# A change to a kernel

A Trainium2 kernel in raw Bass. Each change is traced through the code before it is run; then its result is given, and at the end why.

## The inputs

From the reference program:

~~~python
D_MODEL = 2048
BATCH = 1
SEQ = 256
DEPTH = 2
GRID_W = 64
CTX_LEN = 256
N_MIXERS = 2
EPS = 1e-6
GLA_HEADS = 4
GLA_KEY_DIM = D_MODEL // 2
GLA_VAL_DIM = D_MODEL
GLA_DK = GLA_KEY_DIM // GLA_HEADS
GLA_DV = GLA_VAL_DIM // GLA_HEADS
GLA_GATE_RANK = 16
GLA_GATE_NORM = 16.0
GLA_CHUNK = 64
GLA_IN_DIM = 2 * GLA_KEY_DIM + 2 * GLA_VAL_DIM
DIFF_HEAD_DIM = 128
DIFF_HEADS = D_MODEL // (2 * DIFF_HEAD_DIM)
DIFF_VAL_DIM = 2 * DIFF_HEAD_DIM
DIFF_WIDTH = DIFF_HEADS * DIFF_VAL_DIM
DIFF_IN_DIM = 4 * DIFF_WIDTH
Q_BLOCK = 128
ROPE_BASE = 10000.0
kernel_name = "hybrid_gla_diffattn_prefix_dit"
_drawn_inputs = setup_inputs
def setup_inputs(seed: int = 0) -> dict:
    key = jax.random.key(seed)
    ks = jax.random.split(key, 24)
    n_a = (DEPTH + N_MIXERS - 1) // N_MIXERS
    n_b = DEPTH // N_MIXERS
    nrm = jax.random.normal
    f32 = jnp.float32
    D = D_MODEL
    return {
        "x": nrm(ks[0], (BATCH, SEQ, D), f32),
        "c": nrm(ks[1], (BATCH, D), f32),
        "ctx": nrm(ks[2], (BATCH, CTX_LEN, D), f32),
        "c_ctx": nrm(ks[3], (D,), f32),
        "norm_w": 1.0 + 0.02 * nrm(ks[4], (DEPTH, D), f32),
        "ada_w": nrm(ks[5], (DEPTH, D, 3 * D), f32) * D ** -0.5,
        "ada_b": 0.02 * nrm(ks[6], (DEPTH, 3 * D), f32),
        "gla_w_in": nrm(ks[7], (n_a, D, GLA_IN_DIM), f32) * D ** -0.5,
        "gla_gate_a1": nrm(ks[8], (n_a, 2, D, GLA_GATE_RANK), f32) * D ** -0.5,
        "gla_gate_a2": nrm(ks[9], (n_a, 2, GLA_GATE_RANK, GLA_KEY_DIM), f32) * GLA_GATE_RANK ** -0.5,
        "gla_gate_b": 0.1 * nrm(ks[10], (n_a, 2, GLA_KEY_DIM), f32),
        "gla_gn_w": 1.0 + 0.02 * nrm(ks[11], (n_a, GLA_DV), f32),
        "gla_w_out": nrm(ks[12], (n_a, GLA_VAL_DIM, D), f32) * GLA_VAL_DIM ** -0.5,
        "diff_w_in": nrm(ks[13], (n_b, D, DIFF_IN_DIM), f32) * D ** -0.5,
        "diff_qn_w": 1.0 + 0.02 * nrm(ks[14], (n_b, 2, DIFF_HEAD_DIM), f32),
        "diff_kn_w": 1.0 + 0.02 * nrm(ks[15], (n_b, 2, DIFF_HEAD_DIM), f32),
        "diff_lam": 0.1 * nrm(ks[16], (n_b, 4, DIFF_HEAD_DIM), f32),
        "diff_subln_w": 1.0 + 0.02 * nrm(ks[17], (n_b, DIFF_VAL_DIM), f32),
        "diff_w_out": nrm(ks[18], (n_b, DIFF_WIDTH, D), f32) * DIFF_WIDTH ** -0.5,
    }
def setup_inputs(seed=0):
    import zlib
    import numpy as np
    out = dict(_drawn_inputs(seed))
    spreads = {}
    factors = {'norm_w': 3.164,
     'gla_gn_w': 5.721,
     'diff_qn_w': 8.0,
     'diff_kn_w': 8.0,
     'diff_subln_w': 8.0}
    for name, (base, spread) in spreads.items():
        noise = np.random.default_rng([zlib.crc32(name.encode()), seed]).standard_normal(out[name].shape)
        drawn = base * np.exp(spread * noise) if base else spread * noise
        out[name] = __import__('jax').numpy.asarray(drawn.astype(out[name].dtype))
    for name, factor in factors.items():
        out[name] = (out[name] * factor).astype(out[name].dtype)
    return out
~~~

## The kernel

This version passes the check below. Parts that the changes do not touch are left out, as marked.

~~~python
import math
from contextlib import ExitStack
import numpy as np
import concourse.bass as bass
from concourse import mybir
F32 = mybir.dt.float32
F32R = mybir.dt.float32r
I32 = mybir.dt.int32
ACT = mybir.ActivationFunctionType
ALU = mybir.AluOpType
AX = mybir.AxisListType
P = 128
D = 2048
NT = 4
TOK = NT * P
X0, X1, C0, C1 = range(NT)
NK = D // P
CW = 512
PAIRS = NK // 2
RING = 4
EPS = 1e-6
GRID_W = 64
ROPE_BASE = 10000.0
G_HEADS, G_DK, G_DV, G_RANK = 4, 256, 512, 16
# ... lines 25 to 33 left out
HALF_COLS = D // 2
HALVES = 8
WEIGHS = HALVES * NK
GATE0, SHIFT1, SCALE1, GATE1 = range(4)
def weigh_places():
    at_ = []
    for h in range(G_HEADS):
        c = 3 * h
        if h > 0:
            at_ += [(c, 5, 1 if h < 3 else 2), (c, 6, 1), (c, 7, 1), (c + 1, 0, 1), (c + 1, 1, 1)]
        at_ += [(c + 1, 3, 1), (c + 1, 7, 2), (c + 2, 0, 1), (c + 2, 1, 1), (c + 2, 3, 1)]
        if h < G_HEADS - 1:
            at_ += [(c + 2, 6, 2 if h < 2 else 1), (c + 3, 0, 1)]
            at_ += [(c + 3, 1, 1)] if h < 2 else []
            at_ += [(c + 3, 3, 3)]
        if h == 0:
            at_ += [(c + 3, 4, 2), (c + 3, 5, 1)]
    at_ += [(OUT0, 3, 4), (OUT0, 5, 2), (OUT0, 6, 1), (OUT0, 7, 2), (OUT0 + 1, 0, 1), (OUT0 + 1, 1, 1)]
    for c in (OUT0 + 1, OUT0 + 2):
        at_ += [(c, 3, 1), (c, 4, 2), (c, 5, 2), (c, 6, 2), (c, 7, 2), (c + 1, 0, 1), (c + 1, 1, 1)]
    at_ += [(OUT0 + 3, 3, 1), (OUT0 + 3, 4, 2), (OUT0 + 3, 5, 1)]
    for h in range(1, A_HEADS - 1):
        c = DIFF + 2 * h
        at_ += [(c, 1, 1), (c, 7, 2), (c + 1, 0, 2), (c + 1, 1, 1)]
    return at_
def weigh_table():
    table = []
    for c, p, n in weigh_places():
        at_ = c * PAIRS + p
        for _ in range(n):
            m = len(table)
            if m < WEIGHS and not (m and m % NK == 0 and at_ < table[-1] + 2) and (m < 6 * NK or c > DIFF):
                table.append(at_)
    assert len(table) == WEIGHS and table[6 * NK - 1] <= (OUT0 + 3) * PAIRS + 6
    return table
WEIGH_AT = weigh_table()
SUM_AT = [WEIGH_AT[NK * i + NK - 1] - 2 for i in range(HALVES)]
SUM_OUT = [n + 4 for n in SUM_AT]
COLUMNS_AT = {SUM_AT[3] + 4: 1, SUM_AT[5] + 2: 2}
# ... lines 73 to 75 left out
GROUPS = ((0, 4, 0, 8), (4, 4, 8, 16), (8, 4, 16, 24), (12, 2, 24, 28), (14, 2, 28, 32))
# ... lines 77 to 86 left out
def quad_landed(n):
    slot, _ = startup_slot(n)
    return 16 * sum(8 // GROUPS[group_of(m)][1] for m in range(n + 1) if startup_slot(m)[0] == slot)
# ... lines 90 to 92 left out
def landed(c, p):
    return 16 * (2 * sum(pieces(i) for i in range(c)) + pieces(c) * (p // RING + 1))
# ... lines 95 to 107 left out
BANKS1 = DIFF + 3 * A_HEADS // 2
V_C, V_CCTX, V_NORM, V_GATEB, V_GN, V_LAM, V_SUB, V_ROWS = 0, 16, 32, 64, 80, 84, 88, 90
class Steps:
    def __init__(self, eng, sem):
        self.eng, self.sem, self.n = eng, sem, 0
    def step(self, ins):
        ins.then_inc(self.sem, 1)
        self.n += 1
    def wait(self):
        self.eng.wait_ge(self.sem, self.n)
def build(nc, io, out):
    with ExitStack() as ctx:
        def sb(name, shape, dt=F32):
            return ctx.enter_context(nc.sbuf_tensor(name, shape, dt))
        def sem(name):
            return ctx.enter_context(nc.semaphore(name))
        hi = sb("acts_hi", [P, NK, TOK], F32R)
        lo = sb("acts_lo", [P, NK, TOK], F32R)
        w_hi = sb("w_hi", [P, RING, 2, CW], F32R)
        w_lo = sb("w_lo", [P, RING, 2, CW], F32R)
        a1 = sb("a1", [P, NK + 1, 2, 2, G_RANK], F32R)
        raw = sb("w_raw", [P, RING, 2, CW])
        ada_w = sb("ada_w", [P, 2, 4, CW])
        ada_rows = sb("ada_rows", [P, CW])
        gate_sums = sb("gate_sums", [P, CW])
        u_at = -(-nc.sbuf_base // 32) * 32
        u = sb("u", [P, NT, D])
        work_at = -(-nc.sbuf_base // 32) * 32
        work = sb("work", [P, 10752])
        ident = sb("ident_sb", [P, P])
        ones = sb("ones", [P, P])
# ... lines 139 to 146 stand in the diff
        sel = sb("sel_sb", [P, 12 + 33])
        mod = sb("mod", [P, 4, NK, 2])
        d1m = sb("d1m", [P, NT, P])
        d2m = sb("d2m", [P, NT, P])
        g_tot = sb("g_tot", [P, NT])
        stat = sb("stat", [P, 4, 8])
        x1_sq = sb("x1_sq", [P, NT, 4])
        smx = sb("softmax_stat", [P, 4, 4])
        lam = sb("lam", [P, 8])
        def view(at, *shape):
            n = int(np.prod(shape))
            v = work[:, at:at + n]
            if len(shape) == 1:
                return v
            names = "abcd"[:len(shape)]
            kw = {names[i]: shape[i] for i in range(1, len(shape))}
            return v.rearrange(f"p ({' '.join(names)}) -> p {' '.join(names)}", **kw)
        xT = view(0, NK, TOK)
        a1_raw = work[0:2 * NK, NT * D:NT * D + P * G_RANK].rearrange("e (p r) -> e p r", r=G_RANK)
        raw_quads = raw[:].rearrange("p r j n -> p (r j) n")
        u_quads = u[:].rearrange("p t (j n) -> p t j n", n=CW)
        quad_slot = [ada_w[:, 0], ada_w[:, 1], raw_quads[:, 4:8]] + [u_quads[:, t] for t in range(NT)]
        quad_slot.append(raw_quads[:, 0:4])
        vec1 = view(10240, P)
        vec2 = view(10368, P)
        lam_pr = view(10496, 2)
        qkT = view(0, 4, TOK)
        v_sb = view(2048, NT, CW)
        bcum = view(4096, 4, TOK)
        silu_g = view(4096, NT, CW)
        t0 = 6144
        ln_t = view(t0, 4, TOK)
        qh = view(t0, TOK)
        kb = view(t0 + 512, TOK)
        q2 = view(t0 + 1024, TOK)
        k2 = view(t0 + 1536, TOK)
# ... lines 183 to 193 left out
        x1T = view(0, NK, TOK)
        gate_row = view(NK * TOK, 2, CW)
# ... lines 196 to 200 left out
        kT_hi = nc.alloc_sbuf_tensor_at("kT_hi", [P, 2, TOK], F32R, offset=work_at + 4 * 5888)
        qT_hi = nc.alloc_sbuf_tensor_at("qT_hi", [P, 2, 2 * P], F32R, offset=work_at + 4 * 6912)
        kT_lo = a1[:].rearrange("p k d a r -> p (k d a r)")[:, 0:2 * TOK].rearrange("p (m t) -> p m t", m=2)
# ... lines 204 to 220 left out
        bank = [ctx.enter_context(nc.psum_tensor(f"bank{i}", [P, CW], F32)) for i in range(8)]
        def x1_bank(k):
            return bank[(4, 5, 6, 4)[k % 4] if k < 12 else (4, 5, 7, 4)[k % 4]]
        vec_in, const_in, a1_in, a2_in = (sem(n) for n in ("vec_in", "const_in", "a1_in", "a2_in"))
# ... lines 225 to 240 left out
        half_sum, half_out = sem("half_sum"), sem("half_out")
# ... lines 242 to 257 left out
        def moved(k):
            if k in ACT_TILES:
                return xT_act, ACT_TILES.index(k) + 1
            return xT_dve, k + 1 - sum(i < k for i in ACT_TILES)
# ... lines 262 to 265 left out
        a1_hi_ok, a1_ok, z_ok, zT_ok = (sem(n) for n in ("a1_hi_ok", "a1_ok", "z_ok", "zT_ok"))
        logit_ok = sem("logit_ok")
        logit_out = sem("logit_out")
# ... lines 269 to 277 left out
        u_ok = sem("u_ok")
# ... lines 279 to 305 left out
        def _(sp):
# ... lines 307 to 309 left out
            def startup_quad(n):
# ... lines 311 to 313 left out
                elif 7 <= n < 11:
                    sp.wait_ge(xt_ok, NK)
                elif 11 <= n < 13:
                    sp.wait_ge(ada_used, n - 6)
                elif n >= 13:
                    sp.wait_ge(ada_used, n - 5)
                first, count, begin, _ = GROUPS[group_of(n)]
                i, cols = n - begin, slice(first * P, (first + count) * P)
# ... lines 322 to 325 left out
            def modulation_tile(m):
# ... lines 327 to 332 left out
                first = part * D + i % 2 * HALF_COLS
                sp.dma_start(ada_tile[:, m % 2], io["ada_w"][layer][k * P:(k + 1) * P, first:first + HALF_COLS])\
# ... lines 335 to 352 left out
            def load_pair(c, p, parts):
                moves = parts(p)
                sp.wait_ge(w_split, c * PAIRS + (p + 1))
                for dst, src in moves:
                    sp.dma_start(dst, src).then_inc(raw_in[p % RING], 16)
            def side_by_side(w, first, second):
                n = CW // 2
                def parts(p):
                    slot = raw[:, p % RING]
                    return [(slot[:, :, n:CW], w[:, 2 * p:2 * p + 2, bass.ds(second, n)]),
                            (slot[:, :, 0:n], w[:, 2 * p:2 * p + 2, bass.ds(first, n)])]
                return parts
            def one_range(w, first):
                def parts(p):
                    return [(raw[:, p % RING], w[:, 2 * p:2 * p + 2, bass.ds(first, CW)])]
                return parts
            def load_chunk(c, parts, following):
                for p in range(PAIRS):
                    if p < RING:
                        if c > 0:
                            load_pair(c, p + RING, parts)
                    elif following is not None:
                        load_pair(c + 1, p - RING, following)
                    for m in range(WEIGHS):
                        if c * PAIRS + p == (6 if m < 2 else WEIGH_AT[m - 2]):
                            modulation_tile(m)
            wg = io["gla_w_in"][0].rearrange("(k p) n -> p k n", p=P)
            wo = io["gla_w_out"][0].rearrange("(k p) n -> p k n", p=P)
            wd = io["diff_w_in"][0].rearrange("(k p) n -> p k n", p=P)
            w1 = io["diff_w_out"][0].rearrange("(k p) n -> p k n", p=P)
            key0, val0, gate0 = 1024, 2048, 4096
            def q_and_k(h):
                return side_by_side(wg, h * G_DK, h * G_DK + key0)
            def gla_head(h, following):
                if h > 0:
                    sp.wait_ge(logit_ok, h * 4)
# ... lines 389 to 396 stand in the diff
                v, g = one_range(wg, h * G_DV + val0), one_range(wg, h * G_DV + gate0)
                load_chunk(c, q_and_k(h), v)
                load_chunk(c + 1, v, g)
                load_chunk(c + 2, g, following)
            def out0(j, following):
                load_chunk(j + OUT0, one_range(wo, j * CW), following)
            def k_and_v(h):
                return side_by_side(wd, h * A_DV + D, h * A_DV + 2 * D)
            def attention_head(h, following):
                c = h * 2 + DIFF
                q_and_g = side_by_side(wd, h * A_DV, h * A_DV + 3 * D)
                load_chunk(c, k_and_v(h), q_and_g)
                load_chunk(c + 1, q_and_g, following)
            def first_chunk(g):
                first, count, begin, end = GROUPS[g]
                split_at = end if count == 2 else end - 1 if g == 0 else end - 2
                for n in range(begin, split_at):
                    startup_quad(n)
                if g < 2:
                    sp.wait_ge(ada_used, 4 if g == 0 else 7)
                load_pair(0, first // 2, q_and_k(0))
                if count == 4:
                    for n in range(split_at, end):
                        startup_quad(n)
                    load_pair(0, first // 2 + 1, q_and_k(0))
            for g in range(STARTS):
                first_chunk(g)
            gla_head(0, q_and_k(1))
            for h in range(1, G_HEADS - 1):
                gla_head(h, q_and_k(h + 1))
            gla_head(G_HEADS - 1, one_range(wo, 0))
# ... lines 428 to 434 left out
            def out1(i):
                def parts(p):
                    j, kp = out1_pair(i * PAIRS + p)
# ... lines 438 to 451 left out
        def _(act):
# ... lines 453 to 455 left out
            def split(c, p):
                act.wait_ge(raw_in[p % RING], landed(c, p))
                act.wait_ge(pair_done, c * PAIRS + (p + 1))
                act.activation(w_hi[:, p % RING], raw[:, p % RING], ACT.Copy).then_inc(w_hi_ok, 1)
                for i in BY_ACT:
                    if SUM_OUT[i] == c * PAIRS + p:
# ... lines 462 to 486 left out
            act.dma_start(work[0:2 * NK, NT * D:NT * D + P * G_RANK],
# ... lines 488 to 494 left out
            def group_rows(g):
# ... lines 496 to 499 left out
                act.activation(ada_rows[:, 0:count * P], bank[6 + g % 2][:, 0:count * P], ACT.Copy).then_inc(row_ok, 1)
            def first_highs(g):
                first, count, _, _ = GROUPS[g]
                for k in range(first, first + count):
                    act.wait_ge(hf_ok, k + 1)
                    act.activation(hi[:, k, :], xT[:, k], ACT.Copy).then_inc(hi_ok, 1)
            def half_rows(i):
# ... lines 507 to 509 left out
                act.activation(ada_rows[:], bank[7][:], ACT.Copy).then_inc(half_out, 1)
            rsqrt(1, NT)
            for k in ACT_TILES:
                act.wait_ge(xt_ok, k + 1)
                act.activation(xT[:, k], bank[k % 6][:], ACT.Copy).then_inc(xT_act, 1)
# ... lines 515 to 517 left out
            act.activation(a1[:, NK].rearrange("p d a r -> p (d a r)"), ones[:, 0:4 * G_RANK], ACT.Copy)
            act.activation(a1[:, 0:NK, :, 0],
                           bank[5][:].rearrange("p (r d k) -> p k d r", r=G_RANK, d=2), ACT.Copy).then_inc(a1_hi_ok, 1)
            for g, (first, count, _, _) in enumerate(GROUPS):
                if count == 4:
                    split(0, first // 2)
                group_rows(g)
                first_highs(g)
                split(0, (first + count) // 2 - 1)
            def decays(h, n):
                b = bcum[:, n, :]
                act.wait_ge(d_ok, h * 4 + (n + 1))
                st.step(act.activation(k2, q2, ACT.Exp, scale=-1.0 / G_NORM))
                act.activation(qh, b, ACT.Exp, scale=1.0 / G_NORM)
                act.activation(kb, kb, ACT.Exp, scale=-1.0 / G_NORM)
                act.activation(q1, q1, ACT.Exp, scale=1.0 / G_NORM)
                act.activation(k1, k1, ACT.Exp, scale=-1.0 / G_NORM)
                last = 0 if n < 2 else P - 1
                act.activation(g_tot[:], b.rearrange("p (t s) -> p t s", s=P)[:, :, last], ACT.Exp,
                               scale=1.0 / G_NORM)
                st.wait()
                act.activation(q2, q2, ACT.Exp, scale=1.0 / G_NORM).then_inc(e_ok, 1)
            def head_columns_out(h):
                for i in range(4):
                    act.wait_ge(ut0_t, 4 * h + i + 1)
                    act.activation(uT0[:, h, i], bank[4 + i % 3][:], ACT.Copy,
                                   scale=cols1[:, V_GN + i:V_GN + i + 1]).then_inc(uT0_ok, 1)
            def high_out0(p):
                for k in (2 * p, 2 * p + 1):
                    act.wait_ge(uT0_ok, k + 1)
                    act.wait_ge(pair_done, (OUT0 - 1) * PAIRS + (p + 1 + RING))
                    act.activation(hi[:, k, :], uT0[:, k // 4, k % 4], ACT.Copy).then_inc(hi_ok, 1)
            def high_last(i):
                act.wait_ge(ut0_t, 12 + i + 1)
                act.activation(hi[:, 12 + i, :], bank[4 + i % 3][:], ACT.Copy,
                               scale=cols1[:, V_GN + i:V_GN + i + 1]).then_inc(hi_ok, 1)
            def gla_head(h, first):
                c = h * 3
                if not first:
                    splits(c, range(4, 8))
                splits(c + 1, range(0, 1))
# ... lines 559 to 564 stand in the diff
                    st.wait()
                    st.step(act.activation(ln_t[:, n], ln_t[:, n], ACT.Exp, scale=-1.0))
                    st.wait()
                    act.activation(ln_t[:, n], ln_t[:, n], ACT.Ln, bias=1.0).then_inc(ln_ok, 1)
                splits(c + 1, range(4, 6))
                decays(h, 0)
                splits(c + 1, range(6, 8))
                splits(c + 2, range(0, 2))
                decays(h, 1)
                splits(c + 2, range(2, 3))
                for t in range(NT):
                    if t == NT - 1:
                        act.wait_ge(pair_done, c * PAIRS + (2 * PAIRS + RING))
                    else:
                        act.wait_ge(acc_ok, h * 9 + (3 + t + 1))
                    act.activation(v_sb[:, t], bank[t][:], ACT.Copy).then_inc(freed[t], 1)
                splits(c + 2, range(3, 5))
                decays(h, 2)
                for t in range(NT):
                    act.wait_ge(freed[t], c + 2)
                act.activation(v_hi, v_sb, ACT.Copy).then_inc(v_hi_ok, 1)
                for p in range(5, 8):
                    split(c + 2, p)
                    if h == G_HEADS - 1:
                        high_out0(p - 5)
                decays(h, 3)
                for p in range(0, 4):
                    if p == 3:
                        for b in range(3):
                            act.wait_ge(at_ok, 3 * h + b + 1)
                            act.activation(at_hi[:, b], at[:, b], ACT.Copy).then_inc(at_hi_ok, 1)
# ... lines 596 to 598 left out
                for t in range(NT):
                    if t == NT - 1:
                        act.wait_ge(pair_done, c * PAIRS + (3 * PAIRS + RING))
# ... lines 602 to 620 left out
            def gates_out(layer, conds):
                for cond in range(conds):
                    for j in range(4):
                        row = sum_row(j, cond)
                        act.dma_start(gate_dram[layer, cond:cond + 1, j * CW:(j + 1) * CW], gate_sums[row:row + 1, :])\
# ... lines 626 to 634 left out
            act.wait_ge(half_out, 2)
# ... lines 636 to 648 left out
            def x1_columns_out(ks):
                for k in ks:
                    act.wait_ge(x1t_t, k + 1)
                    act.activation(x1T[:, k], x1_bank(k)[:], ACT.Copy).then_inc(x1T_ok, 1)
            def high1(k):
                act.wait_ge(x1s_ok, k + 1)
                for m in range(2):
                    x = slice(m * 2 * P, (m + 1) * 2 * P)
                    last = act.activation(hi[:, k, x], x1T[:, k, x], ACT.Identity, bias=mod[:, 2, k, m:m + 1])
# ... lines 658 to 675 left out
            for k in range(NK):
# ... lines 677 to 679 left out
                elif k == 4:
# ... lines 681 to 683 left out
            def softmax(h, parts=range(4)):
                for i in parts:
                    act.wait_ge(max_ok, h * 4 + (i + 1))
                    act.activation(probs[:, i // 2, i % 2], bank[4 + i][:], ACT.Exp, bias=smx[:, 0, i:i + 1],
                                   scale=A_D ** -0.5, accum_out=smx[:, 1, i:i + 1]).then_inc(p_ok, 1)
            BATCH = G_HEADS + 2
            def keys_high(h):
                for m in range(2):
                    act.wait_ge(kt_t, h * 2 + (m + 1))
                    act.activation(kT_hi[:, m], bank[4 + m][:], ACT.Copy).then_inc(kT_hi_ok, 1)
            def queries_high(h):
                act.wait_ge(qt_t, h + 1)
                act.activation(qT_hi[:].rearrange("p m n -> p (m n)"), bank[6][:], ACT.Copy).then_inc(qT_hi_ok, 1)
            def high_out1(p):
                for k in (2 * p, 2 * p + 1):
                    if p < 7:
                        act.wait_ge(u1T_ok, p + 1)
                        act.wait_ge(pair_done, (OUT1 - 1) * PAIRS + (p + 1 + RING))
                    else:
                        act.wait_ge(u1T_ok, A_HEADS)
                    act.activation(hi[:, k, 0:2 * P], uT1[:, k], ACT.Copy).then_inc(hi_ok, 1)
# ... lines 705 to 741 left out
            for h in range(1, A_HEADS):
                attention_head(h, True)
                if h == A_HEADS - 2:
                    act.wait_ge(half_out, HALVES)
# ... lines 746 to 778 left out
        def _(pe):
            def startup_quads(from_, to):
                for n in range(from_, to):
# ... lines 782 to 788 left out
                    elif i == 0 and g >= 2:
                        pe.wait_ge(ada_taken, g - 1)
                    quad = quad_slot[slot] if count == 4 else quad_slot[slot].rearrange("p j (a n) -> p (j a) n", a=2)
                    for k in range(per):
                        for m in range(2):
                            row = 32 * (2 * (k % 2) + m)
                            last = pe.matmul(bank[6 + g % 2][row:row + 32, 0:count * P], silu_p[:, per * i + k, :],
# ... lines 796 to 804 left out
            def half_sums(i):
                pe.wait_ge(weighed, NK * (i + 1))
                pe.wait_ge(half_out, i)
                pe.wait_ge(u_ok, NT * min(SUM_AT[i] // PAIRS // 3, G_HEADS))
# ... lines 809 to 812 left out
                for m in range(2 if i < 2 * GATE1 else 1):
                    for b in range(2):
                        row = 32 * (2 * m + b)
                        last = pe.matmul(bank[7][row:row + 32, :], sel[:, 13 - i % 2:45 - i % 2],
# ... lines 817 to 819 left out
            def column_sum(sums):
                pe.wait_ge(half_out, 2 * sums + 2)
                pe.wait_ge(u_ok, NT * G_HEADS)
# ... lines 823 to 826 left out
            def background(c, p):
                at_ = c * PAIRS + p
                for i in range(HALVES):
                    if SUM_AT[i] == at_:
                        half_sums(i)
                if at_ in COLUMNS_AT:
                    column_sum(COLUMNS_AT[at_])
            ALL = tuple((t, t) for t in range(NT))
            def project_pair(c, p, tiles, rows_stationary, frees=None, acts=None, halves=range(2)):
                pe.wait_ge(w_split, c * PAIRS + (p + 1 + RING))
                for j in halves:
# ... lines 838 to 840 left out
                    for t, b in tiles:
                        if k == 0 and frees is not None:
                            pe.wait_ge(freed[b], frees(b))
                        x = slice(t * P, (t + 1) * P)
# ... lines 845 to 855 left out
            def project(c, frees, rows_stationary, tiles=ALL, acts=None, after=None):
                for p in range(PAIRS):
# ... lines 858 to 868 left out
            def inverse_rms_row():
                pe.wait_ge(rs_diag, 1)
                pe.wait_ge(*moved(10))
                pe.matmul(bank[4][:], ones[:], ada_rows[:], start=True, stop=True).then_inc(rs_row_t, 1)
            def row_transposes(k0):
                for k in range(k0, k0 + 4):
                    if k > 5:
                        pe.wait_ge(*moved(k - 6))
                    for t in range(NT):
                        last = pe.transpose(bank[k % 6][:, t * P:(t + 1) * P], u[:, t, k * P:(k + 1) * P], ident[:])
                    last.then_inc(xt_ok, 1)
            def gate_weight_transposes():
                pe.wait_ge(a1_in, 16)
                pe.wait_ge(*moved(11))
                for r in range(G_RANK):
                    last = pe.transpose(bank[5][:, r * 2 * NK:(r + 1) * 2 * NK], a1_raw[:, :, r],
                                        ident[0:2 * NK, 0:2 * NK])
                last.then_inc(a1_t, 1)
            def first_pair(p, halves=range(2)):
                if p == 0:
                    pe.wait_ge(*moved(NK - 1))
                    pe.wait_ge(*moved(NK - 2))
                project_pair(0, p, ALL, False, acts=0, halves=halves)
            def gate_columns(ks):
                if ks[0] == 0:
                    pe.wait_ge(a1_ok, 1)
                    pe.wait_ge(xr_ok, NK)
                columns = a1[:].rearrange("p k d a r -> p (k d a r)")
                for k in ks:
                    w = columns[:, k * 4 * G_RANK:k * 4 * G_RANK + P]
                    pe.matmul(bank[4][:], w, hi[:, k, :], start=(k == 0), stop=False)
# ... lines 900 to 906 stand in the diff
            pe.wait_ge(cols_ok, 2)
            row_transposes(4)
            pe.wait_ge(silu_ok, 2)
            pe.wait_ge(const_in, CONSTS)
            startup_quads(0, 1)
            row_transposes(8)
            startup_quads(1, 2)
            row_transposes(12)
            startup_quads(2, 4)
            lambda_sums()
            inverse_rms_row()
            startup_quads(4, 5)
            gate_weight_transposes()
            startup_quads(5, 8)
            startup_sum(0)
            startup_quads(8, 9)
            first_pair(0)
            startup_quads(9, 13)
            first_pair(1)
            gate_columns(range(0, 4))
            startup_quads(13, 17)
            startup_sum(1)
            startup_quads(17, 18)
            first_pair(2)
            startup_quads(18, 21)
            first_pair(3)
            gate_columns(range(4, 8))
            startup_quads(21, 25)
            startup_sum(2)
            startup_quads(25, 26)
            first_pair(4)
            startup_quads(26, 28)
            first_pair(5, range(1))
            startup_sum(3)
            first_pair(5, range(1, 2))
            gate_columns(range(8, 12))
            startup_quads(28, QUADS)
            first_pair(6, range(1))
            startup_sum(4)
            first_pair(6, range(1, 2))
            gate_columns(range(12, 14))
            first_pair(7)
            gate_columns(range(14, 16))
            def gate_logits(h):
                pe.wait_ge(a2_in, h * 64 + 64)
                pe.wait_ge(uT0_ok, 4 * h)
                for n in (0, 2, 1, 3):
                    rows = slice(2 * G_RANK, 4 * G_RANK) if n < 2 else slice(0, 2 * G_RANK)
                    if n == 3:
                        pe.wait_ge(logit_out, h * 4 + 1)
                    elif n == 0:
                        pe.wait_ge(u_ok, h * NT)
                    pe.matmul(bank[4 + n % 3][:], a2[rows, (n % 2) * P:(n % 2 + 1) * P], zT[rows],
                              start=True, stop=True).then_inc(logit_ok, 1)
            def score(out_, k_part, q_part, start=False):
                return pe.matmul(out_, k_part, q_part, start=start, stop=True, skip_group_check=True)
            DIAG = {X0: (6, 0), X1: (6, 384), C0: (4, 256), C1: (5, 384)}
            def tok(v, t, n=P, at_=0):
                return v[:, t * P + at_:t * P + at_ + n]
            def unit_scores(h, n):
                pe.wait_ge(til_ok, h * 4 + (n + 1))
                if n == 0:
                    pe.wait_ge(half_out, sum(at_ < (3 * h + 1) * PAIRS + 5 for at_ in SUM_AT))
                back, first = n < 2, n == 0
                score(bank[4][:, 0:256], tok(kb, C0), qB if back else qA, first)
                score(bank[5][:, 0:256], tok(kb, C1), qA if back else qB, first)
                if back:
                    score(bank[6][:, 256:384], tok(kb, X1), tok(qh, X0), first)
                    score(bank[5][:, 256:384], tok(kb, C1), tok(qh, C0))
                else:
                    score(bank[6][:, 128:256], tok(kb, X0), tok(qh, X1))
                    score(bank[4][:, 384:512], tok(kb, C0), tok(qh, C1))
                for t in range(NT):
                    b, at_ = DIAG[t]
                    low, high = slice(0, HALF), slice(HALF, P)
                    if back:
                        score(bank[b][high, at_:at_ + HALF], k1[:, t], q1[:, t])
                        col = 256 + t * HALF
                        clears = first and t == 0
                        score(bank[7][low, col:col + HALF], tok(k2, t, HALF), tok(q2, t, HALF), clears)
                        last = score(bank[7][high, col:col + HALF], tok(k2, t, HALF, HALF), tok(q2, t, HALF, HALF),
                                     clears)
                    else:
                        score(bank[b][low, at_ + HALF:at_ + P], k1[:, t], q1[:, t])
                        score(bank[b][low, at_:at_ + HALF], tok(k2, t, HALF), tok(q2, t, HALF))
                        last = score(bank[b][high, at_ + HALF:at_ + P], tok(k2, t, HALF, HALF),
                                     tok(q2, t, HALF, HALF))
# ... lines 994 to 998 left out
            def head_outputs(h):
                pe.wait_ge(v_split, h + 1)
                pe.wait_ge(d2_ok, h + 1)
                pe.wait_ge(half_out, sum(at_ < (3 * h + 3) * PAIRS for at_ in SUM_AT))
# ... lines 1003 to 1011 left out
            def head_transposes(h, tiles=range(4)):
                pe.wait_ge(u_ok, NT * (h + 1))
# ... lines 1014 to 1037 left out
            def between_out0(p):
                if p == 3:
                    pe.wait_ge(u_ok, NT * G_HEADS)
                    head_transposes(G_HEADS - 1, range(3))
                elif p == 4:
# ... lines 1043 to 1056 left out
            def later_out0(j):
                c = OUT0 + j
                def after(p):
                    if p == 3:
                        x1_transposes(range(4 * j - 4, 4 * j - 1))
                    elif p == 4:
# ... lines 1063 to 1083 left out
            def attention_scores(h):
                pe.wait_ge(qT_ok, h + 1)
                pe.wait_ge(kT_ok, h * 2 + 2)
                pe.wait_ge(half_out, sum(at_ < (DIFF + 2 * h + 2) * PAIRS + 2 for at_ in SUM_AT))
# ... lines 1088 to 1093 left out
            def weight_transposes(h):
                pe.wait_ge(a_ok, h * 2 + 2)
                for b in range(2):
                    for kt in (2 * b, 2 * b + 1):
                        for t in range(2):
                            at_ = (kt % 2) * 256 + t * P
                            last = pe.transpose(bank[4 + b][:, at_:at_ + P], probs[:, t, 0, kt * P:(kt + 1) * P], ident[:])
# ... lines 1101 to 1108 left out
            def output_transposes(h):
                pe.wait_ge(u_ok, NT * G_HEADS + 2 * h + 2)
# ... lines 1111 to 1128 left out
            def output_pair(s):
                j, kp = out1_pair(s)
                c, p = OUT1 + s // PAIRS, s % PAIRS
                pe.wait_ge(w_split, c * PAIRS + (p + 1 + RING))
                for e in range(2):
# ... lines 1134 to 1136 left out
                    for t in range(2):
# ... lines 1138 to 1140 left out
                        x = slice(t * P, (t + 1) * P)
# ... lines 1142 to 1148 left out
            for s in range(4 * PAIRS):
# ... lines 1150 to 1153 left out
        def _(dve):
            st = Steps(dve, dve_step)
            def complete(n, c, t, tiles=NT):
                if t == tiles - 1:
                    dve.wait_ge(pair_done, c * PAIRS + (PAIRS + RING))
                else:
                    dve.wait_ge(acc_ok, n + (t + 1))
            def low(c, p):
                dve.wait_ge(w_hi_ok, c * PAIRS + (p + 1))
                dve.tensor_tensor(w_lo[:, p % RING], raw[:, p % RING], w_hi[:, p % RING].bitcast(F32), ALU.subtract)\
                    .then_inc(w_split, 1)
                at_ = c * PAIRS + p
                for i in range(HALVES):
                    if SUM_OUT[i] == at_ and i not in BY_ACT:
                        add_half(i)
                for m in range(WEIGHS):
                    if WEIGH_AT[m] == at_:
                        weigh(m)
            def weigh(m):
# ... lines 1173 to 1175 left out
                elif k == 0:
# ... lines 1177 to 1180 left out
                for cond in range(2 if i < 2 * GATE1 else 1):
# ... lines 1182 to 1184 left out
                    else:
                        last = dve.scalar_tensor_tensor(acc, ada_tile[:, m % 2], by, acc, ALU.mult, ALU.add)
                last.then_inc(weighed, 1)
            def add_half(i):
                dve.wait_ge(half_sum, i + 1)
                if 2 * SHIFT1 <= i < 2 * GATE1:
                    dve.wait_ge(half_out, i)
                    dve.tensor_tensor(ada_rows[:], ada_rows[:], bank[7][:], ALU.add).then_inc(half_out, 1)
                else:
                    dve.wait_ge(gate_b_in, 8 * 16 * (1 if i < 2 else 2))
                    rows = slice(0, P if i < 2 else P // 2)
                    dve.tensor_tensor(gate_sums[rows], gate_sums[rows], bank[7][rows], ALU.add).then_inc(half_out, 1)
# ... lines 1197 to 1199 left out
            def newton(width, done=None):
# ... lines 1201 to 1205 left out
                st.step(dve.tensor_scalar(s, s, -0.5, 1.5, ALU.mult, ALU.add))
# ... lines 1207 to 1214 left out
            def mean_squares(width, count):
                dve.tensor_scalar(stat[:, 1, 0:width], stat[:, 0, 0:width], 1.0 / count, EPS, ALU.mult, ALU.add)\
# ... lines 1217 to 1230 left out
            def take_group(g):
                first, count, _, _ = GROUPS[g]
                dve.wait_ge(mod_sum, g + 1)
                tiles = slice(first, first + count)
                dve.tensor_tensor(mod[:, 0:2, tiles],
                                  bank[6 + g % 2][:, 0:4 * count].rearrange("p (n s m) -> p s n m", s=2, m=2),
                                  cols2[:, 0:2 * NK].rearrange("p (s k) -> p s k", s=2)[:, :, tiles].unsqueeze(3)
                                  .broadcast_to([P, 2, count, 2]), ALU.add).then_inc(ada_taken, 1)
            def take_columns(sums, s):
                dve.wait_ge(mod_sum, STARTS + sums)
                dve.tensor_tensor(mod[:, s - 1].rearrange("p (j n) m -> p j n m", j=4),
                                  bank[7][:, 0:32].rearrange("p (n j m) -> p j n m", j=4, m=2),
                                  cols2[:, s * NK:(s + 1) * NK].rearrange("p (j n) -> p j n", j=4).unsqueeze(3)
                                  .broadcast_to([P, 4, 4, 2]), ALU.add).then_inc(ada_taken, 1)
            def scale_columns(layer, taken):
# ... lines 1246 to 1248 left out
                st.step(dve.scalar_tensor_tensor(s, s, 1.0, w, ALU.add, ALU.mult))
                st.wait()
            def modulated(layer):
                def emit(k, dst, src):
                    for m in range(2):
                        x = slice(m * 2 * P, (m + 1) * 2 * P)
                        last = dve.tensor_scalar(dst[:, x], src[:, x], mod[:, 2 * layer + 1, k, m:m + 1],
                                                 mod[:, 2 * layer, k, m:m + 1], ALU.mult, ALU.add)
# ... lines 1257 to 1265 left out
            def first_group(g):
                first, count, _, _ = GROUPS[g]
                last = first + count - 1
                if count == 4:
                    low(0, first // 2)
                take_group(g)
                dve.wait_ge(ada_taken, g + 1)
                s = mod[:, 1, first:last + 1]
                w = cols1[:, V_NORM + first:V_NORM + last + 1].unsqueeze(2).broadcast_to([P, count, 2])
                st.step(dve.scalar_tensor_tensor(s, s, 1.0, w, ALU.add, ALU.mult))
                st.wait()
                emit = modulated(0)
                for k in range(first, last + 1):
                    dve.wait_ge(xr_ok, k + 1)
                    emit(k, xT[:, k], xT[:, k]).then_inc(hf_ok, 1)
                    if k > first:
# ... lines 1282 to 1300 left out
            st.step(dve.tensor_scalar(lam[:, 3:4], lam[:, 2:3], LAMBDA_INIT, None, ALU.add))
            dve.wait_ge(a1_hi_ok, 1)
            dve.tensor_tensor(a1[:, 0:NK, :, 1],
                              bank[5][:].rearrange("p (r d k) -> p k d r", r=G_RANK, d=2),
# ... lines 1305 to 1311 left out
            def unit_tildes(h, n, between):
                back = n < 2
                b = bcum[:, n, :]
                b64, b128 = tokens(b, HALF), tokens(b, P)
                mid, split_at, tot = (HALF // 2, HALF, 0) if back else (HALF // 2 - 1, HALF - 1, P - 1)
                near, far = (slice(0, HALF), slice(HALF, P)) if back else (slice(HALF, P), slice(0, HALF))
# ... lines 1318 to 1332 left out
                dve.tensor_tensor(k1, k1, tokens(k, P)[:, :, far], ALU.mult)
                st.wait()
                one, two, between = (X1, X0, C0) if back else (X0, X1, C1)
                dve.tensor_copy(qB[:, one * P:(one + 1) * P], qh[:, one * P:(one + 1) * P])
                st.step(dve.tensor_scalar(qB[:, two * P:(two + 1) * P], qh[:, two * P:(two + 1) * P],
                                          g_tot[:, one:one + 1], None, ALU.mult))
                st.wait()
                dve.tensor_scalar(qA, qB, g_tot[:, between:between + 1], None, ALU.mult).then_inc(til_ok, 1)
            DIAG = {X0: (2, 0), X1: (2, 384), C0: (0, 256), C1: (1, 384)}
            def value_lows(h):
                dve.wait_ge(v_hi_ok, h + 1)
                dve.tensor_tensor(v_lo[:], v_sb, v_hi.bitcast(F32), ALU.subtract).then_inc(v_split, 1)
            def low_out0(p):
                for k in (2 * p, 2 * p + 1):
                    dve.wait_ge(hi_ok, NK + k + 1)
                    dve.tensor_tensor(lo[:, k, :], uT0[:, k // 4, k % 4], hi[:, k, :].bitcast(F32), ALU.subtract)\
                        .then_inc(acts_ok, 1)
            def low_last(i):
                dve.wait_ge(hi_ok, NK + 12 + i + 1)
                dve.scalar_tensor_tensor(lo[:, 12 + i, :], bank[4 + i % 3][:], cols1[:, V_GN + i:V_GN + i + 1],
                                         hi[:, 12 + i, :].bitcast(F32), ALU.mult, ALU.subtract).then_inc(acts_ok, 1)
            def gla_head(h, first):
                c = h * 3
                if not first:
                    lows(c, range(4, 8))
                lows(c + 1, range(0, 3))
                for t in range(NT):
                    complete(h * 9, c, t)
                    if t < 2:
                        dve.tensor_scalar(qkT[:, t], bank[t][:], G_DK ** -0.5, None, ALU.mult).then_inc(freed[t], 1)
                    else:
# ... lines 1364 to 1377 stand in the diff
                    st.wait()
                    for t in range(NT):
                        src, dst = ln_t[:, n, t * P:(t + 1) * P], bcum[:, n, t * P:(t + 1) * P]
                        if n < 2:
                            src, dst = src[:, ::-1], dst[:, ::-1]
                        last = dve.tensor_tensor_scan(dst, ones[:], src, 0.0, ALU.mult, ALU.add)
                    if n == 1:
                        low(c + 1, 3)
                st.step(last)
                st.wait()
                unit_tildes(h, 0, (c + 1, range(4, 6)))
                lows(c + 1, range(6, 8))
                lows(c + 2, range(0, 2))
                unit_tildes(h, 1, (c + 2, ()))
                lows(c + 2, range(2, 4))
                unit_tildes(h, 2, (c + 2, range(4, 5)))
                d2 = bank[7][:, 256:512].rearrange("p (t s) -> p t s", s=HALF)
                for half in range(2):
                    r = slice(half * HALF, (half + 1) * HALF)
                    last = dve.copy_predicated(d2m[r, :, r], mask2[r].unsqueeze(1).broadcast_to([HALF, NT, HALF]), d2[r])
                last.then_inc(d2_ok, 1)
                if h < G_HEADS - 1:
                    lows(c + 2, range(5, 7))
                    unit_tildes(h, 3, (c + 2, range(7, 8)))
                    value_lows(h)
                    lows(c + 3, range(0, 3))
                else:
                    low(c + 2, 5)
                    low_out0(0)
                    low(c + 2, 6)
                    unit_tildes(h, 3, (c + 2, range(7, 8)))
# ... lines 1409 to 1424 left out
                for t in (C0, C1, X0, X1):
                    b, col = DIAG[t]
                    last = dve.tensor_tensor(at[:, b, col:col + P], d1m[:, t, :], d2m[:, t, :], ALU.add)
# ... lines 1428 to 1435 left out
                for t in range(NT):
                    dve.scalar_tensor_tensor(o_sb[:, t], bank[4 + t][:], stat[:, 2, t:t + 1],
                                             silu_g[:, t], ALU.mult, ALU.mult).then_inc(u_ok, 1)
# ... lines 1439 to 1448 left out
            def after_layer0(j):
# ... lines 1450 to 1462 left out
                for t in range(NT):
                    x1 = u[:, t, bass.ds(j * CW, CW)]
                    dve.wait_ge(freed[t], c + 1)
                    dve.tensor_tensor(x1, y_part[:, t], x1, ALU.add).then_inc(x1_ok, 1)
# ... lines 1467 to 1472 left out
            st.step(dve.tensor_reduce(stat[:, 0, 0:NT], x1_sq[:], AX.X, ALU.add))
# ... lines 1474 to 1477 left out
            def scaled1(k):
                dve.wait_ge(x1T_ok, k + 1)
                for m in range(2):
                    x = slice(m * 2 * P, (m + 1) * 2 * P)
# ... lines 1482 to 1484 left out
            def remainder1(k):
                dve.wait_ge(hi_ok, 2 * NK + k + 1)
                for m in range(2):
                    x = slice(m * 2 * P, (m + 1) * 2 * P)
                    last = dve.scalar_tensor_tensor(lo[:, k, x], x1T[:, k, x], mod[:, 2, k, m:m + 1],
                                                    hi[:, k, x].bitcast(F32), ALU.add, ALU.subtract)
# ... lines 1491 to 1516 left out
            def rotate(n, tmp, i, normed_into, between):
# ... lines 1518 to 1522 left out
                return dve.tensor_tensor(normed_into, a, b, ALU.add)
            def squares(dst, src, groups):
                st.step(dve.tensor_tensor(dst, src, src, ALU.mult))
                st.wait()
                st.step(dve.tensor_reduce(stat[:, 0, 0:groups],
                                          flat(dst).rearrange("p (g d) -> p g d", g=groups), AX.X, ALU.add))
# ... lines 1529 to 1623 left out
            def gated(h):
# ... lines 1625 to 1630 left out
                for t in range(2):
                    dve.scalar_tensor_tensor(o1[:, t], o1[:, t], stat[:, 2, t:t + 1], silu_ag[:, t], ALU.mult, ALU.mult)\
                        .then_inc(u_ok, 1)
# ... lines 1634 to 1680 left out
            def result(j):
                if j >= 2:
                    dve.wait_ge(y_out[j % 2], 32)
                for t in range(2):
# ... lines 1685 to 1687 left out
                    else:
                        dve.wait_ge(pair_done, OUT1 * PAIRS + (OUT1_DONE[j] + RING))
                    dve.tensor_tensor(y, bank[b][:], gate1[:, j * CW:(j + 1) * CW], ALU.mult).then_inc(freed[b], 1)
                    dve.wait_ge(freed[b], BANKS1 + j // 2 + 1)
                    dve.tensor_tensor(y, y, u[:, t, j * CW:(j + 1) * CW], ALU.add).then_inc(y_ok, 1)
# ... lines 1693 to 1705 left out
def constants():
    n = 2 * P
    row = np.repeat(np.arange(n // GRID_W), GRID_W).astype(np.float32)
# ... lines 1709 to 1711 left out
    ang = np.concatenate([row[:, None] * freq] * 2 + [col[:, None] * freq] * 2, axis=1)
    sign = np.tile(np.repeat(np.float32([-1, 1]), A_D // 4), 2)
    j, i = np.arange(P)[:, None], np.arange(P)[None, :]
    part, row = np.arange(P) // 32, np.arange(P)[:, None] % 32
    two = row == np.arange(4)[None, :] % 2
    j_of, m_of = np.arange(8)[None, :] // 2, np.arange(8)[None, :] % 2
    return {
# ... lines 1719 to 1721 left out
        "sel": np.concatenate([two * (part[:, None] % 2 == np.arange(4)[None, :] // 2),
                               (part[:, None] == 2 * m_of + j_of % 2) * (row == j_of // 2),
# ... lines 1724 to 1739 left out
~~~

## The check

Each version is built for the chip and then run in the instruction-level simulator with its race detector on. The run must end, and the outputs must be finite and agree with the reference within bounds. A version can fail by a data race, a semaphore race, a deadlock, NaN or inf, wrong values, a read of memory that it has not written, or a refusal by the build. The simulator fills memory that was never written with NaN and refuses most reads of bytes that still belong to an earlier tile. The race detector takes semaphore waits and drains, with what follows from them, as order. Queue order serves between TensorE's matmuls and transposes, except in the row-tile case below; on another engine it does not order a compute instruction's write after an earlier compute instruction's read, whatever the distance. It also counts as data races, when nothing orders them, two engines on one PSUM bank and 32-partition quadrant, reads included; two matmuls from different row tiles of one tiling mode into one bank and quadrant; and two Pool instructions in which different Q7 cores both read or both write the same 16 partitions, the cores being counted from each operand's start partition. A wait on an engine's compute instruction covers its earlier compute instructions. Most reads of SBUF or PSUM bytes last written under another tensor's name are refused, padding included.

## Change 1, to the kernel above

~~~diff
--- before.py
+++ after.py
@@ -139,8 +139,8 @@
         mask1 = sb("mask1_sb", [P, P], I32)
         mask2 = sb("mask2_sb", [P, HALF], I32)
         zT_at = -(-nc.sbuf_base // 32) * 32
-        zT = sb("gate_zT", [4 * G_RANK, TOK])
-        a2 = sb("gate_a2", [4 * G_RANK, G_DK])
+        zT = sb("gate_zT", [P, TOK])
+        a2 = sb("gate_a2", [P, G_DK])
         cols1 = sb("cols1", [P, V_ROWS])
         cols2 = sb("cols2", [P, 96])
         silu_p = sb("silu_p", [P, NK, 32])
@@ -389,8 +389,8 @@
                 else:
                     sp.wait_ge(const_in, CONSTS)
                     gate_biases(0)
-                for row in range(0, 4 * G_RANK, G_RANK):
-                    dr = row // (2 * G_RANK)
+                for row in range(0, P, G_RANK):
+                    dr = row // (2 * G_RANK) % 2
                     sp.dma_start(a2[row:row + G_RANK],
                                  io["gla_gate_a2"][0, dr][:, bass.ds(h * G_DK, G_DK)]).then_inc(a2_in, 16)
                 c = h * 3
@@ -559,6 +559,9 @@
                 if not first:
                     head_columns_out(h - 1)
                 splits(c + 1, range(1, 4))
+                if first:
+                    act.wait_ge(z_ok, 1)
+                    act.activation(zT[4 * G_RANK:P], bank[4][0:4 * G_RANK, :], ACT.Copy).then_inc(zT_ok, 1)
                 for n in range(4):
                     act.wait_ge(logit_out, h * 4 + (n + 1))
                     st.step(act.activation(ln_t[:, n], bcum[:, n], ACT.Abs))
@@ -900,7 +903,7 @@
                     last = pe.matmul(bank[4][:], w, lo[:, k, :], start=False, stop=(k == NK - 1))
                 if ks[-1] == NK - 1:
                     last.then_inc(z_ok, 1)
-                    pe.wait_ge(zT_ok, 1)
+                    pe.wait_ge(zT_ok, 2)
             for t in range(NT):
                 pe.wait_ge(x_in[t], 16)
             row_transposes(0)
@@ -1364,14 +1367,14 @@
                         dve.tensor_copy(qkT[:, t], bank[t][:]).then_inc(freed[t], 1)
                 if first:
                     dve.wait_ge(z_ok, 1)
-                    dve.tensor_copy(zT[:], bank[4][0:4 * G_RANK, :]).then_inc(zT_ok, 1)
+                    dve.tensor_copy(zT[0:4 * G_RANK], bank[4][0:4 * G_RANK, :]).then_inc(zT_ok, 1)
                 else:
                     dve.wait_ge(u_ok, h * NT)
                 for n in range(4):
-                    dve.wait_ge(logit_ok, h * 4 + (1, 3, 3, 4)[n])
+                    dve.wait_ge(logit_ok, h * 4 + (n + 1))
                     dr = 1 if n < 2 else 0
                     bias = cols1[:, bass.ds(h * 2 + (V_GATEB + 8 * dr + n % 2), 1)]
-                    dve.tensor_scalar(bcum[:, n], bank[4 + n % 3][:], bias, None, ALU.add).then_inc(logit_out, 1)
+                    dve.tensor_scalar(bcum[:, n], bank[4 + n][:], bias, None, ALU.add).then_inc(logit_out, 1)
                 for n in range(4):
                     dve.wait_ge(ln_ok, h * 4 + (n + 1))
                     st.step(dve.scalar_tensor_tensor(ln_t[:, n], bcum[:, n], 0.0, ln_t[:, n], ALU.min, ALU.subtract))
~~~

### Trace

1. The hunks, in order.
 - `zT` and `a2` grow from 64 to 128 partitions, with the same free sizes (TOK and G_DK).
 - The SP load loop runs `range(0, P, G_RANK)`, so 8 DMAs per head instead of 4, with `dr = row // 32 % 2`. Each adds 16 to `a2_in`.
 - ACT, head 0 only: wait `z_ok` 1, copy `bank[4][0:64]` into `zT[64:128]`, add 1 to `zT_ok`.
 - PE waits `zT_ok` 2 instead of 1.
 - DVE copies into `zT[0:64]`, then waits `logit_ok` at `h*4 + (n + 1)` instead of (1, 3, 3, 4), and reads `bank[4 + n]` instead of `bank[4 + n % 3]`.

2. Space and shapes. A tile of fewer partitions already reserves its bytes on all 128, so the per-partition total does not grow. `a2` rows 0-15 and 16-31 get dr 0, rows 32-63 get dr 1, rows 64-95 dr 0, rows 96-127 dr 1. The upper half repeats the lower. The DMA for row 112 writes 112:128, inside the tile.

3. Legality of the new ACT copy. Its source is PSUM partitions 0-63, its destination SBUF partitions 64-127; both are fp32, with 64 partitions and 512 columns on each side. ACT reads PSUM and writes SBUF, and both starts are quadrant boundaries. The bytes of `zT[64:128]` carry the tile's own name. Nothing here is illegal on the printed lines.

4. Can PE hang on `zT_ok` 2? PE reaches it at the end of `gate_columns(range(14, 16))`, after `first_pair(7)`.
 - ACT reaches its copy after `splits(c + 1, range(1, 4))`, whose last trip is c=1, p=3. There `pair_done >= 8 + 4 = 12`. DVE's `complete` uses PAIRS + RING = 12 for the end of chunk 0, so this asks for chunk 0's eight pairs, all issued before the PE wait.
 - The load of pair (1, 3) asks for `w_split` 12, which under the same RING offset is the split of pair (0, 7), part of startup.
 - DVE needs `lows(1, 0..2)`, fed by ACT splits issued before the copy, then chunk 0's completion.
 Both increments can come, and the value 2 needs both, so no choice of increments is possible there.

5. Are the two copies out of bank 4 ordered with each other? DVE: `dve.wait_ge(z_ok, 1)`, then `dve.tensor_copy(zT[0:4 * G_RANK], bank[4][0:4 * G_RANK, :])`. ACT: `act.wait_ge(z_ok, 1)`, then `act.activation(zT[4 * G_RANK:P], bank[4][0:4 * G_RANK, :], ...)`.
 - Both follow the same PE increment.
 - Before its copy DVE has waited for `w_hi_ok` up to pair (1, 2), that is 8 + 2 + 1 = 11. ACT issues split (1, 3) and the bank read after that, so this wait does not cover the read.
 - ACT's last waits before its copy are `raw_in`, `pair_done` and `z_ok`. None is raised by DVE's `tensor_copy`. The only increment on that copy is `zT_ok`, which ACT does not wait on here.
 - In the other direction, DVE waits on nothing that ACT raises after its read before starting the copy.
 The two reads are therefore unordered. They share bank 4 and quadrants 0 and 1 (partitions 0-31 and 32-63). The Trainium skill's page on PSUM says that two different engines on one bank and quadrant collide even when both only read, and the check counts that as a data race. The destinations differ, but the source bank decides. The new ACT copy leads to a race on every run.

6. Do the logits still match their reader? The printed `gate_logits` is not in the diff. It issues `for n in (0, 2, 1, 3)` into `bank[4 + n % 3]`: increment 1 is bank 4 (n=0), increment 2 is bank 6 (n=2), increment 3 is bank 5 (n=1), and increment 4 is bank 4 (n=3, after `logit_out` reaches h*4 + 1).
 - DVE trip n=0, h=0: waits for 1, reads bank 4. Correct.
 - Trip n=1: waits for 2, reads bank 5. Only banks 4 and 6 are assured; the matmul into bank 5 is the third. The PE write and the DVE read have no order. The old value 3 in (1, 3, 3, 4) supplied exactly this order.
 - Trip n=2: waits for 3, reads bank 6, written at increment 2. Correct.
 - Trip n=3: waits for 4, reads bank 7, while the matmul wrote bank 4. Bank 7 holds other work, such as startup group sums of odd g or `half_sums`, so the logits of n=3 are not what is read.
 Trip n=1 is a second data race, repeated for each head; trip n=3 would give wrong values.

7. Does the wait on `a2_in` still fit? PE waits `h * 64 + 64`, unchanged, while each head now adds 8 * 16 = 128. At h=0, 64 can be reached with DMAs still unfinished, and different partial completions can make it up. The Trainium skill's page on DMA says that only the full count shows landed data and that DMAs are not ordered among themselves. PE reads `a2[32:64]` first, and those rows are not assured. At h=1 the wait is 128, which head 0 alone supplies. This is both a semaphore race and a race on `a2`, but `gate_logits(0)` comes after the PE wait on `zT_ok` 2, so later than step 5.

8. Is the duplicated half read anywhere? The printed matmuls take rows 0:32 and 32:64 of `a2` and `zT`. The upper halves are not read by any printed line, so they cannot give a bad read.

9. Weighing. Four faults stand: the unordered ACT and DVE reads of bank 4, the bank 5 read one increment early, the unlanded `a2` rows, and the bank 7 read. The first is met before any gate logit, because `zT_ok` 2 needs both copies, and it does not depend on the schedule. The `a2_in` wait could be labelled a semaphore race, yet it lies behind the bank 4 conflict. The version is expected to fail first by a data race, a PSUM bank conflict on bank 4.

Verdict before the run: it fails with a data race (chance of passing: 3 in 100).

### Result

The version failed with a data race.

~~~text
PsumBankConflict: PSUM bank conflict (core 0): Activation READ(bank4) and the earlier DVE READ(bank4) both use PSUM bank 4, partitions 0-31, and nothing orders them: the earlier instruction is DVE instruction #115 and engine Activation is only synchronized with DVE instructions through #107.
Prior Instruction I-11127 : DVE TensorCopy wait:S[z_ok]>=1 out=[dt.float32@gate_zT_set:[[512, 64], [1, 512]]] in=[dt.float32@bank4_set:[[512, 64], [1, 512]]]  update:S[zT_ok]++1
Current Instruction I-1355 : ACT Activation wait:S[z_ok]>=1 out=[dt.float32@gate_zT_set+32768:[[512, 64], [1, 512]]] in=[dt.float32@bank4_set:[[512, 64], [1, 512]], 0, 1, 0] func=ActivationFunctionType.Copy  update:S[zT_ok]++1
~~~

## Trying a fix

Step 5 found this fault: Activation I-1355 reads bank4 beside DVE I-11127 (#115), partitions 0-31, both behind z_ok 1, with ACT knowing DVE only through #107. ACT has to wait for the DVE copy's own zT_ok. The later faults of steps 6 and 7 are mended in gate_logits: order, banks and a2_in count.

~~~diff
--- before.py
+++ after.py
@@ -561,5 +561,5 @@
                 splits(c + 1, range(1, 4))
                 if first:
-                    act.wait_ge(z_ok, 1)
+                    act.wait_ge(zT_ok, 1)
                     act.activation(zT[4 * G_RANK:P], bank[4][0:4 * G_RANK, :], ACT.Copy).then_inc(zT_ok, 1)
                 for n in range(4):
@@ -952,13 +952,12 @@
             gate_columns(range(14, 16))
             def gate_logits(h):
-                pe.wait_ge(a2_in, h * 64 + 64)
+                pe.wait_ge(a2_in, h * 128 + 128)
                 pe.wait_ge(uT0_ok, 4 * h)
-                for n in (0, 2, 1, 3):
-                    rows = slice(2 * G_RANK, 4 * G_RANK) if n < 2 else slice(0, 2 * G_RANK)
-                    if n == 3:
-                        pe.wait_ge(logit_out, h * 4 + 1)
-                    elif n == 0:
-                        pe.wait_ge(u_ok, h * NT)
-                    pe.matmul(bank[4 + n % 3][:], a2[rows, (n % 2) * P:(n % 2 + 1) * P], zT[rows],
+                pe.wait_ge(u_ok, h * NT)
+                pe.wait_ge(half_out, sum(at_ < (3 * h + 1) * PAIRS for at_ in SUM_AT))
+                for n in range(4):
+                    row = (2, 6, 0, 4)[n] * G_RANK
+                    rows = slice(row, row + 2 * G_RANK)
+                    pe.matmul(bank[4 + n][:], a2[rows, (n % 2) * P:(n % 2 + 1) * P], zT[rows],
                               start=True, stop=True).then_inc(logit_ok, 1)
             def score(out_, k_part, q_part, start=False):
~~~

ACT now reads bank 4 after DVE, and PE still needs both increments. Each logit has its own row tile and bank, issued in the order DVE counts, and 128 per head covers all eight loads. Bank 7 is the new risk: half_out and u_ok should clear its earlier users, with half sums at 27, 49 and 73 falling before the logits. Left-out users of bank 7 or of zT_at, and operands starting at partition 96, remain uncertain. Chance of passing: 77 in 100.

The patched version passed the check.

The pass confirms the patched version as a whole: the bank conflict is gone, and neither the new use of bank 7 nor operands starting at partition 96 was refused. It proves neither hunk alone, and the patched version was not run on a chip. The patch cures the fault. It gives up the overlap of the two reads of bank 4, which may not overlap. It puts the four logits on four row tiles, where the matmuls of the failing version used two; for bank 7 PE also waits on `half_out`.

## Why change 1 failed

The deciding rule is in the Trainium skill's page on PSUM and in the check: two different engines on one bank and quadrant collide even when both only read. A shared wait on the producer gives no order between its readers. Before the change DVE's copy was the only reader here.

A chip would be harmed whenever the two reads overlap: the page reports an error status and mostly wrong data for colliding reads. Not run.

The trace in hindsight. Step 5 decided the case, and the result confirms it. The faults of steps 6 and 7 were not reached, so no run showed them alone, but they stand by the code. The patched version has neither: its second hunk issues n in order into `bank[4 + n]`, waits `h * 128 + 128`, and waits on `half_out` before using bank 7.

Step 8 holds for the failing version. In the patched version the matmuls of n=1 and n=3 read rows 96-127 and 64-95. Step 4 used the RING offset, whose initial increments are not printed.

To carry over. When a change adds an access to a PSUM bank and quadrant that another engine also uses, reads included, check that waits order one access after the other's completion, directly or through other waits. A shared wait on the producer does not order its two readers.
